# A change to a kernel

A Trainium2 kernel in raw Bass. Each change is traced through the code before it is run; then its result is given, and at the end why.

## The inputs

From the reference program:

~~~python
D_MODEL = 1024
BATCH = 1
SEQ = 128
DEPTH = 2
DEC_BATCH = 1
DEC_SEQ = 256
PAST_LEN = 128
GRID_W = 64
HA = 4
DHA = 64
A_W = HA * 2 * DHA
POOL_WINDOWS = (2, 4, 8, 16)
POOL_G = 4
POOL_GC = 128
POOL_W = POOL_G * POOL_GC
HC = 8
KVC = 2
REPC = HC // KVC
DHC = 64
WINDOW = 128
C_W = HC * DHC
N_BRANCH = 3
BRANCH_W = 512
QBLK = 128
SPLITS = (A_W, A_W, A_W, POOL_W, C_W, KVC * DHC, KVC * DHC)
IN_W = sum(SPLITS)
ROPE_BASE = 10000.0
ROT_HALF = 32
D_FF = 2816
N_EXP = 8
TOP_K = 2
D_FF_E = 1408
N_DENSE = (DEPTH + 1) // 2
N_MOE = DEPTH // 2
EPS = 1e-6
NEG_INF = -1e30
kernel_name = "hybrid_diffusion_prefix_step"
F32 = jnp.float32
_drawn_inputs = setup_inputs
def setup_inputs(seed: int = 0) -> dict:
    key = jax.random.key(seed)
    ks = iter(jax.random.split(key, 40))
    def nrm(shape, scale=1.0):
        return jax.random.normal(next(ks), shape, F32) * scale
    def gain(shape):
        return 1.0 + nrm(shape, 0.05)
    D = D_MODEL
    return {
        "x_prompt": nrm((BATCH, SEQ, D)),
        "x_sample": nrm((DEC_BATCH, DEC_SEQ, D)),
        "cache_diff_k": nrm((DEC_BATCH, DEPTH, PAST_LEN, HA, 2, DHA)),
        "cache_diff_v": nrm((DEC_BATCH, DEPTH, PAST_LEN, HA, 2 * DHA)),
        "cache_win_k": nrm((DEC_BATCH, DEPTH, PAST_LEN, KVC, DHC)),
        "cache_win_v": nrm((DEC_BATCH, DEPTH, PAST_LEN, KVC, DHC)),
        "c": nrm((DEC_BATCH, D)),
        "c_ctx": nrm((D,)),
        "w_ada": nrm((DEPTH, D, 6 * D), 0.5 * D ** -0.5),
        "b_ada": nrm((DEPTH, 6 * D), 0.01),
        "norm1_g": gain((DEPTH, D)),
        "norm2_g": gain((DEPTH, D)),
        "w_in": nrm((DEPTH, D, IN_W), D ** -0.5),
        "w_gate": nrm((DEPTH, D, N_BRANCH * D), D ** -0.5),
        "lam_p": nrm((DEPTH, 4, DHA), 0.1),
        "subln_g": gain((DEPTH, 2 * DHA)),
        "w_pool": nrm((DEPTH, POOL_G, POOL_GC, POOL_GC), POOL_GC ** -0.5),
        "pool_scale": gain((DEPTH, POOL_W)),
        "sink": nrm((DEPTH, HC), 0.5),
        "w_branch": nrm((DEPTH, N_BRANCH, BRANCH_W, D), BRANCH_W ** -0.5),
        "w_out": nrm((DEPTH, D, D), D ** -0.5),
        "w_ff_gate": nrm((N_DENSE, D, D_FF), D ** -0.5),
        "w_ff_up": nrm((N_DENSE, D, D_FF), D ** -0.5),
        "w_ff_down": nrm((N_DENSE, D_FF, D), D_FF ** -0.5),
        "w_router": nrm((N_MOE, D, N_EXP), D ** -0.5),
        "w_ex_gate": nrm((N_MOE, N_EXP, D, D_FF_E), D ** -0.5),
        "w_ex_up": nrm((N_MOE, N_EXP, D, D_FF_E), D ** -0.5),
        "w_ex_down": nrm((N_MOE, N_EXP, D_FF_E, D), D_FF_E ** -0.5),
        "final_g": gain((D,)),
    }
def setup_inputs(seed=0):
    import zlib
    import numpy as np
    out = dict(_drawn_inputs(seed))
    spreads = {}
    factors = {'cache_win_k': 3.122,
     'cache_win_v': 3.073,
     'b_ada': 2.898,
     'subln_g': 4.454,
     'pool_scale': 4.079,
     'sink': 22.681,
     'norm2_g': 2.674}
    for name, (base, spread) in spreads.items():
        noise = np.random.default_rng([zlib.crc32(name.encode()), seed]).standard_normal(out[name].shape)
        drawn = base * np.exp(spread * noise) if base else spread * noise
        out[name] = __import__('jax').numpy.asarray(drawn.astype(out[name].dtype))
    for name, factor in factors.items():
        out[name] = (out[name] * factor).astype(out[name].dtype)
    return out
~~~

## The kernel

This version passes the check below. Parts that the changes do not touch are left out, as marked.

~~~python
import math
from contextlib import ExitStack
import numpy as np
import concourse.bass as bass
from concourse import mybir
F32 = mybir.dt.float32
F32R = mybir.dt.float32r
ALU = mybir.AluOpType
ACT = mybir.ActivationFunctionType
X = mybir.AxisListType.X
P = 128
D = 1024
KD = D // P
DEPTH = 2
BLK = 3
T = BLK * P
GRID_W = 64
HA, DHA = 4, 64
HC, KVC, DHC = 8, 2, 64
# ... lines 20 to 29 left out
N_EXP = 8
N_HALF = D_FF // F_U
MAX_TASKS = N_EXP + (2 * T - 1) // (P + 1)
RING = 3
SLOT = 16 * P
# ... lines 35 to 40 left out
MRAW = 6
# ... lines 42 to 49 left out
ADA_SLOTS = (8, 4, 8, 7, 6, 6)
ADA_FROM = (0, 8, 12, 26, 36, 42, 20, 33)
GAP1, GAP2 = 6, 7
GAP_SLOTS = {GAP1: 6, GAP2: 3}
# ... lines 54 to 65 left out
SQS = (0, 1, 1 + N_HALF, 2 + N_HALF)
SQ0 = (0, BLK, BLK + 5 * N_HALF, BLK + 5 + 5 * N_HALF)
# ... lines 68 to 74 left out
SH1, SC1, G1, SH2, SC2, G2 = (8 * i for i in range(6))
def shape_constants():
    ident = np.eye(P, dtype=np.float32)
# ... lines 78 to 103 left out
    before = (q[:, None] < q[None, :]).astype(np.float32)
# ... lines 105 to 108 left out
C_MASK, C_ROPE, C_TRI, C_POOL = 128, 384, 512, 576
POOL_COLS = 4 * (T + 2 * P)
C_SLOT = C_POOL + POOL_COLS
SLOT_COLS = 2 * P + BLK
def prefix_step_kernel(nc, a, outs, const):
    y_prompt, y_sample, new_dk, new_dv, new_wk, new_wv = outs
    ctx = ExitStack()
    with ctx:
        top = [(nc.sbuf_base + 31) // 32 * 32]
        sb_end = nc.sbuf_base + nc.sbuf_bytes_remaining
        def at(name, cols, offset, dt=F32, shape=None):
            return nc.alloc_sbuf_tensor_at(name, [P] + list(shape or [cols]), dt, offset=offset)
        def place(name, shape, dt=F32):
            n = int(np.prod(shape)) * 4
            t = nc.alloc_sbuf_tensor_at(name, [P] + list(shape), dt, offset=top[0])
            top[0] += (n + 31) // 32 * 32
            return t
        def sem(name):
            return ctx.enter_context(nc.semaphore(name))
# ... lines 128 to 131 left out
        xT_at = top[0]
        xT = place("xT", [KD, T])
        hhi_at = top[0]
        hhi = place("hhi", [KD, T], F32R)
        hlo_at = top[0]
        hlo = place("hlo", [KD, T], F32R)
        scratch_at = top[0]
        macc = place("macc", [KD, T])
        gbuf_at = top[0]
        gbuf = place("gbuf", [4, T])
        oraw_at = top[0]
        oraw = place("oraw", [4, T])
        ohi_at = top[0]
        ohi = place("ohi", [4, T], F32R)
        olo_at = top[0]
        olo = place("olo", [4, T], F32R)
        rcol = place("rcol", [2, BLK])
        cst = place("cst", [C_POOL])
        ones = place("ones", [P])
        epsc = place("epsc", [1])
        wpool = place("wpool", [4, P])
        wrout = place("wrout", [KD, 32])
        selz = place("selz", [7 * N_EXP])
# ... lines 155 to 160 stand in the diff
        amul = place("amul", [DEPTH, 2, KD, 2])
        subg = place("subg", [DEPTH])
        sinkr = place("sinkr", [DEPTH, HC])
        lamp = place("lamp", [DEPTH, 2])
# ... lines 165 to 168 left out
        posx = place("posx", [BLK, N_EXP])
# ... lines 170 to 176 left out
        shared = top[0]
# ... lines 178 to 207 left out
        hidlo = at("hidlo", KF * T, shared + KF * T * 4, F32R, [KF, T])
        sil = at("sil", 2 * T, shared + 2 * KF * T * 4, shape=[2, T])
        val = at("val", 2 * T, shared + 2 * KF * T * 4 + 3072, shape=[2, T])
# ... lines 211 to 217 stand in the diff
        xgl = at("xgl", D, moe_at + 4 * D, F32R, [KD, P])
        xrow = at("xrow", D, moe_at + 8 * D)
        ymax = at("ymax", BLK * D, xT_at, shape=[BLK, D])
        ymin = at("ymin", BLK * D, scratch_at, shape=[BLK, D])
        esil = at("esil", 512, oraw_at)
        lrow = at("lrow", T, oraw_at)
# ... lines 224 to 229 stand in the diff
        owner = at("owner", NQ * N_EXP, gbuf_at + 1536, shape=[NQ, N_EXP])
        by_task = at("by_task", BLK * NQ * N_EXP, gbuf_at + 1536 + 4 * NQ * N_EXP, shape=[BLK, NQ, N_EXP])
        slotc_at = gbuf_at + 1536 + 4 * (BLK + 1) * NQ * N_EXP
        slotc = at("slotc", SLOT_COLS, slotc_at)
# ... lines 234 to 239 left out
        ssum = at("ssum", 2 * T, olo_at + 3072, shape=[2, T])
# ... lines 241 to 245 left out
        ident = cst[:, 0:P]
# ... lines 247 to 249 left out
        ps = ctx.enter_context(nc.psum_tensor("ps", [P, 8, 512], F32))
# ... lines 251 to 260 left out
        res_done, half_done, down_m = sem("res_done"), sem("half_done"), sem("down_m")
        rstd_ready, rms_bc = sem("rstd_ready"), sem("rms_bc")
        init_in, ones_set = sem("init_in"), sem("ones_set")
        x_tr, x_ev, v_tr, v_ev = sem("x_tr"), sem("x_ev"), sem("v_tr"), sem("v_ev")
        sil_zeroed, silc_ready, pick_ready = sem("sil_zeroed"), sem("silc_ready"), sem("pick_ready")
        sqs_done, mod_done = sem("sqs_done"), sem("mod_done")
        sq_done, ssq_done, xn_done, hf_done = sem("sq_done"), sem("ssq_done"), sem("xn_done"), sem("hf_done")
# ... lines 268 to 271 left out
        layer_in = [sem(f"layer_in{l}") for l in range(DEPTH)]
# ... lines 273 to 282 left out
        merge_top = sem("merge_top")
# ... lines 284 to 290 stand in the diff
        xr_in, xg_tr, xgh_done, xg_ready = sem("xr_in"), sem("xg_tr"), sem("xgh_done"), sem("xg_ready")
        token_part = sem("token_part")
        half_rows, half_high = sem("half_rows"), sem("half_high")
# ... lines 294 to 300 left out
        sil_done, hid_done, unit_done = sem("sil_done"), sem("hid_done"), sem("unit_done")
# ... lines 302 to 307 stand in the diff
        lam_done, lam_sums, chain_p = sem("lam_done"), sem("lam_sums"), sem("chain_p")
        rt_sub, rt_exp, wrout_in = sem("rt_sub"), sem("rt_exp"), sem("wrout_in")
# ... lines 310 to 377 left out
        def _(sp):
# ... lines 379 to 496 left out
            last = sp.value_load(tasks[0:1, NQ:NQ + 1], min_val=N_EXP - 1, max_val=MAX_TASKS - 1)
# ... lines 498 to 512 left out
        def _(pool):
# ... lines 514 to 533 left out
            pool.wait_ge(sil_zeroed, 2)
            pool.dma_start(wrout[:, :, 0:N_EXP], a["w_router"][0].rearrange("(k p) e -> p k e", p=P)).then_inc(wrout_in, 16)
            pool.wait_ge(res_done, 8)
            for half in range(2):
                pool.dma_start(yd.rearrange("(t p) d -> p t d", p=P)[:, :, 512 * half:512 * half + 512],
                               cst[:, 0:512].unsqueeze(1).to_broadcast([P, MAX_TASKS, 512])).then_inc(yd_out, 16)
            pool.wait_ge(unit_done, 8 + 8 * N_HALF)
            pool.wait_ge(gap_done, sum(GAP_SLOTS.values()))
# ... lines 542 to 551 stand in the diff
                               ).then_inc(rows_in, 16)
            pool.dma_start(rows[:, 2, :], a["final_g"].rearrange("(o d) -> o d", o=1).to_broadcast([P, D])
                           ).then_inc(rows_in, 16)
            def gather(n, col):
                pool.indirect_dma_start(xrow[:, :], None, h2d, bass.IndirectOffsetOnAxis(ap=idxi[:, col:col + 1], axis=0)
                                        ).then_inc(xr_in, 16)
            def store(q):
# ... lines 559 to 565 stand in the diff
            with pool.Fori(0, last) as q:
# ... lines 567 to 572 left out
            pool.wait_ge(yd_out, last * 16 + 32)
# ... lines 574 to 581 left out
        def _(pe):
# ... lines 583 to 588 left out
            def ada_product(phase, i):
                n, last, bank = ada_slot(phase, i), ADA_SLOTS[phase] - 1, 7
                if phase == 0:
                    i, last = i % 2, 1
# ... lines 593 to 599 left out
            def gap_product(phase, i):
                last = GAP_SLOTS[phase] - 1
# ... lines 602 to 626 left out
            def mean_squares(i):
                parts = [ssum[:, 0, :], macc[:, 6, :], macc[:, 7, :]]
                if i == 2:
                    parts[1:1] = [ssum[:, 1, :], macc[:, 4, :], macc[:, 5, :]]
                for n, part in enumerate(parts):
                    left = len(parts) - n
                    if n == 0:
                        pe.wait_ge(sqs_done, SQS[i])
                    elif left <= 4:
                        pe.wait_ge(sq_done, SQ0[i] + (3 if left > 2 else 6 - left))
                    for b in range(BLK):
                        t = slice(b * P, (b + 1) * P)
                        mm = pe.matmul(ps[:, sum_bank(i) + b, 0:1], part[:, t], ones[:, 0:1], start=(n == 0), stop=(left == 1))
                mm.then_inc(ssq_done, 1)
# ... lines 641 to 658 stand in the diff
                mm.then_inc(x2_tr, 1)
# ... lines 660 to 853 left out
            def head_squares(l):
                pe.wait_ge(osq_done, l + 1)
                for h in range(4):
                    g = slice(32 * h, 32 * h + 32)
                    mm = pe.matmul(ps[g, 4, 0:T], ones[:, 0:32], osq[:, h, :], start=True, stop=True,
                                   tile_position=(0, 32 * h))
# ... lines 860 to 931 left out
            def out_projection(l):
# ... lines 933 to 947 left out
                for j in range(2, 4):
                    n = out_slot(l, j)
# ... lines 950 to 981 stand in the diff
                for c in range(1, 4):
                    mm = pe.matmul(ps[:, 6, 0:32], ones[:, :], selz[:, 24 - 8 * c:56 - 8 * c], start=False, stop=(c == 3))
# ... lines 984 to 994 stand in the diff
            def slots_of(n):
                pe.wait_ge(gat_ready, n)
                pe.matmul(ps[:, 7, 0:1], gat[:, 0, :], ones[:, 0:1], start=True, stop=True).then_inc(idx_mm, 1)
# ... lines 998 to 1008 left out
            def expert_task(q, more):
# ... lines 1010 to 1070 left out
            def experts():
                first_rows()
                pe.wait_ge(pos_ready, 1)
                last = pe.value_load(tasks[0:1, NQ:NQ + 1], min_val=N_EXP - 1, max_val=MAX_TASKS - 1)
# ... lines 1075 to 1160 left out
            for l in range(DEPTH):
# ... lines 1162 to 1166 left out
                branch(l, 1)
# ... lines 1168 to 1175 stand in the diff
                    experts()
        @block.scalar
        def _(act):
# ... lines 1179 to 1220 left out
            def square(m0, m1):
                act.activation(macc[:, m0:m1, :], xT[:, m0:m1, :], ACT.Square).then_inc(sq_done, 1)
            def root(i):
                if i == 0:
                    act.wait_ge(sq_done, BLK)
                else:
                    act.wait_ge(ssq_done, i)
                sums = ps[:, sum_bank(i):sum_bank(i) + BLK, 0] if i else rcol[:, 1, :]
                act.activation(rcol[:, 0, :], sums, ACT.Sqrt, scale=1.0 / D, bias=epsc[:, 0:1]).then_inc(rms_done, 1)
            def residual_turned(b):
                act.wait_ge(x2_tr, b + 1)
                act.activation(xtok2[:, b, :], ps[:, 2 * b:2 * b + 2, :].rearrange("p a c -> p (a c)"), copy).then_inc(x2_ev, 1)
            def modulate(i):
# ... lines 1234 to 1241 stand in the diff
                            hi(win_turn(0, 1))
                        if p == 3:
                            hi(win_turn(0, 2))
                            act.activation(lamp[:, :, :], lamp[:, :, :], ACT.Exp).then_inc(v_ev, 1)
                        if p:
                            ada_group(p)
                        act.wait_ge(mods_ready, p + 1)
                    single = p == 0 and i in (1, 2)
                    if single:
                        act.wait_ge(mod_done, 4 * i + 1)
                        act.activation(hhi[:, 0, :], macc[:, 0, :], copy).then_inc(first_high, 1)
                    act.wait_ge(xn_done, 4 * i + p + 1)
                    k = 2 * p + single
                    for v, t in ((0, slice(P, T)), (1, slice(0, P))):
                        act.activation(macc[:, k, t], macc[:, k, t], ACT.Identity,
                                       scale=amul[:, l, which, k, v:v + 1],
# ... lines 1258 to 1266 stand in the diff
                    ada_end((GAP1, GAP2)[i - 1])
# ... lines 1268 to 1296 left out
            def turned_evac(l, ti):
# ... lines 1298 to 1300 left out
                if b1 > b0 + 1:
                    dst, scale = (qTA, DHA ** -0.5) if ti == 1 else (qTC, DHC ** -0.5)
# ... lines 1303 to 1333 left out
            def attention(l, kind):
                st0, it0, phase = 24 * l + 12 * kind, 24 * l + 12 * kind, 2 + 2 * l + kind
                def exps(t):
# ... lines 1337 to 1341 left out
                    for m in range(2):
                        x = act.activation(ebuf[:, p, m, k], ps[:, 2 * p + m, c], ACT.Exp,
                                           bias=small[:, p, m:m + 1], accum_out=small[:, p, 2 + m:3 + m])
# ... lines 1345 to 1430 left out
            def expert_task(q, more):
                n0 = UNITS_AT[1]
                for s in range(E_UNIT):
                    if s and (more or s + 2 < E_UNIT):
                        expert_hi(s + 2, q)
                    if s in (2, 6, 10):
                        c = s // 4
                        act.wait_ge(mm_done, q * E_UNIT + (n0 + s))
                        act.wait_ge(val_done, q * 3 + (c + 3))
                        act.activation(esil[:, 0:CHUNKS[c]], ps[:, 2 * (c % 2), 0:CHUNKS[c]], ACT.Silu).then_inc(esil_done, 1)
# ... lines 1441 to 1446 stand in the diff
                        gathered(q + 2, q * E_UNIT + (n0 + E_GU))
                    if s == E_UNIT - 3 and not more:
                        act.wait_ge(choice_tr, 1)
                        act.activation(gat[:, :, :].rearrange("p b c -> p (b c)"), ps[:, 7, 0:T], copy).then_inc(choice_ready, 1)
                        act.wait_ge(row_ready, 1)
                        for b in (1, 2, 0):
                            act.wait_ge(ymin_in[b], 16)
                            act.activation(ymin[:, b, :], ymin[:, b, :], ACT.Identity, scale=wrow[:, 0, b:b + 1]
                                           ).then_inc(ymin_scaled, 1)
                if more:
                    expert_hi(E_UNIT + 2, q)
                act.wait_ge(mm_done, q * E_UNIT + (n0 + E_UNIT))
                act.wait_ge(yd_out, q * 16 + 32)
                act.activation(ysb[:, 0:512], ps[:, 4, :], copy).then_inc(ya_ev, 1)
            def experts():
                act.activation(fin[:, 1, 0:1], epsc[:, :], copy).then_inc(ya_ev, 1)
# ... lines 1463 to 1473 stand in the diff
                    expert_task(q, True)
                expert_task(last, False)
                act.activation(fin[:, 1, 0:1], epsc[:, :], ACT.Sqrt)
                for b in range(BLK):
                    act.wait_ge(fin_x, b + 1)
                    act.activation(ysq[:, :], xtok2[:, b, :], ACT.Square, accum_out=fin[:, 0, b:b + 1]).then_inc(fin_sq, 1)
# ... lines 1480 to 1517 left out
            for l in range(DEPTH):
# ... lines 1519 to 1554 left out
                for half in range(2):
                    k = slice(4 * half, 4 * half + 4)
                    act.wait_ge(mm_done, gate_slot(l, 2, 1, 1) + 1)
                    act.wait_ge(merge_done, 6 * l + 5 + half)
                    act.activation(hhi[:, k, :], macc[:, k, :], copy, scale=0.5).then_inc(mh_done, 1)
# ... lines 1560 to 1566 stand in the diff
                        hi(out_slot(l, j + 2))
                    if j:
                        act.wait_ge(res_done, 8 * l + 2 * j)
                        square(2 * j - 2, 2 * j)
                table(ACT.Sqrt)
# ... lines 1572 to 1591 stand in the diff
        def _(dve):
            count = [0]
            def link(ins):
                count[0] += 1
                ins.then_inc(chain_v, 1)
                dve.wait_ge(chain_v, count[0])
            def lo(n):
# ... lines 1599 to 1601 left out
                dve.tensor_tensor(wlo[:, n % RING, :], raw[:, n % RING, :], whi[:, n % RING, :].bitcast(F32),
                                  ALU.subtract).then_inc(lo_done, 1)
# ... lines 1604 to 1610 left out
            def reciprocal_root(i):
                dve.wait_ge(rms_done, i + 1)
                dve.reciprocal(rcol[:, 1, :], rcol[:, 0, :]).then_inc(rstd_ready, 1)
            def scaled(i, p):
                dve.wait_ge(rms_bc, i + 1)
                ch = slice(2 * p, 2 * p + 2)
# ... lines 1617 to 1625 left out
            def first_channel(i):
# ... lines 1627 to 1632 left out
                x.then_inc(mod_done, 1)
                dve.tensor_tensor(macc[:, 1, :], xT[:, 1, :], ps[:, 6, 0:T], ALU.mult).then_inc(xn_done, 1)
                dve.wait_ge(first_high, i)
                dve.tensor_tensor(hlo[:, 0, :], macc[:, 0, :], hhi[:, 0, :].bitcast(F32), ALU.subtract).then_inc(first_ready, 1)
            def h_low(i, p):
                k = slice(2 * p + (p == 0 and i in (1, 2)), 2 * p + 2)
                dve.wait_ge(hf_done, 4 * i + p + 1)
                dve.tensor_tensor(hlo[:, k, :], macc[:, k, :], hhi[:, k, :].bitcast(F32), ALU.subtract).then_inc(h_ready, 1)
            def normalise(i):
                for p in range(4):
                    if p == 0 and i in (1, 2):
                        first_channel(i)
# ... lines 1645 to 1654 stand in the diff
                m = mods[:, l, c0:c1]
# ... lines 1656 to 1664 left out
            def first_modulations(g):
                dve.wait_ge(ada_read, g + 1)
                ch = slice(2 * g, 2 * g + 2)
# ... lines 1668 to 1805 left out
            def residual(l, n, j):
                for c in range(2):
# ... lines 1808 to 1812 left out
                    for v, t in ((0, slice(P, T)), (1, slice(0, P))):
# ... lines 1814 to 1824 stand in the diff
                gt, eq = (rcmp[:, i].rearrange("p b (e j) -> p b e j", e=8) for i in range(2))
                first_wins = tri.rearrange("p (e j) -> p e j", e=8).unsqueeze(1).to_broadcast(pairs)
# ... lines 1827 to 1832 left out
                link(dve.tensor_reduce(mx, lg, X, ALU.max))
                dve.tensor_tensor(lg, lg, mx.unsqueeze(2).to_broadcast([P, BLK, 8]), ALU.subtract).then_inc(rt_sub, 1)
# ... lines 1835 to 1842 stand in the diff
                link(dve.tensor_scalar(count, ps[:, 6, 24:32], 2 * P + 0.5, None, ALU.is_gt))
# ... lines 1844 to 1859 left out
                link(dve.tensor_tensor(base, slotc[:, P:P + NQ], base, ALU.subtract))
                link(dve.tensor_scalar(base, base, float(P), 1.0, ALU.mult, ALU.add))
# ... lines 1862 to 1867 stand in the diff
                link(x)
                link(dve.tensor_reduce(posq[:, :, :], by_task[:, :, :, :], X, ALU.add))
                link(dve.tensor_tensor(posq[:, :, :], posq[:, :, :], base.unsqueeze(1).to_broadcast([P, BLK, NQ]),
                                       ALU.subtract))
# ... lines 1872 to 1879 stand in the diff
                dve.wait_ge(rt_exp, 1)
# ... lines 1881 to 1911 left out
            def token_matrix(pos, q):
# ... lines 1913 to 1917 left out
                dve.tensor_tensor(gat[:, 0, :], gat[:, 0, :], gat[:, 1, :], ALU.add).then_inc(token_part, 1)
                dve.wait_ge(token_part, 2 * q + 2)
                dve.tensor_tensor(gat[:, 0, :], gat[:, 0, :], gat[:, 2, :], ALU.add).then_inc(gat_ready, 1)
# ... lines 1921 to 1923 left out
            def gathered_low(n):
# ... lines 1925 to 1935 stand in the diff
                dve.tensor_tensor(wlo[:, m % RING, 0:E_USED[m]], mraw[m % MRAW][:, 0:E_USED[m]],
                                  whi[:, m % RING, 0:E_USED[m]].bitcast(F32), ALU.subtract).then_inc(lo_done, 1)
            def expert_task(q, more):
                n0 = UNITS_AT[1]
                for s in range(E_UNIT):
# ... lines 1941 to 1948 left out
                    if s in (6, 10, 14):
                        c = (s - 6) // 4
                        dve.wait_ge(ehh_done, q * 3 + (c + 1))
                        k = slice(4 * c, 4 * c + CHUNKS[c] // P)
# ... lines 1953 to 1958 stand in the diff
                    if s == 6 and more:
# ... lines 1960 to 1978 left out
                dve.tensor_copy(ysb[:, 512:D], ps[:, 5, :]).then_inc(yv_ev, 1)
# ... lines 1980 to 1986 stand in the diff
                    link(dve.tensor_tensor(ymin[:, b, :], y, rows[:, 1 if b == 0 else 0, :], ALU.mult))
                    return dve.tensor_tensor(xtok2[:, b, :], xtok2[:, b, :], ymin[:, b, :], ALU.add)
# ... lines 1989 to 1992 left out
                def scaled(b):
                    dve.wait_ge(fin_std, b + 1)
# ... lines 1995 to 2001 stand in the diff
                    from_rows(b)
# ... lines 2003 to 2005 left out
            def units():
                n0 = UNITS_AT[0]
                for u in range(N_HALF):
                    def unit_lo(s):
                        used = len(DOWN[s - GU]) * D if GU <= s < UNIT else SLOT
                        dve.wait_ge(hi_done, u * UNIT + split_count(n0 + s + 1))
                        dve.tensor_tensor(wlo[:, s % RING, 0:used], raw[:, s % RING, 0:used],
                                          whi[:, s % RING, 0:used].bitcast(F32), ALU.subtract).then_inc(lo_done, 1)
# ... lines 2014 to 2025 left out
                    for m in range(KD):
# ... lines 2027 to 2036 left out
                        if m == 4:
                            dve.wait_ge(sq_done, u * 5 + (SQ0[1] + 7))
                            dve.tensor_tensor(ssum[:, :, :], macc[:, 0:2, :], macc[:, 2:4, :], ALU.add).then_inc(sqs_done, 1)
            dve.memset(rope_t[:, :, :], 0.0).then_inc(unit_done, 8)
# ... lines 2041 to 2046 stand in the diff
                dve.wait_ge(x_tr, b + 1)
                dve.tensor_copy(xT[:, :, b * P:(b + 1) * P],
# ... lines 2049 to 2051 left out
            for l in range(DEPTH):
# ... lines 2053 to 2088 left out
                for j in range(4):
# ... lines 2090 to 2093 left out
                    if j == 2:
                        first_sum(SQ0[2 * l + 1])
# ... lines 2096 to 2104 stand in the diff
                    units()
# ... lines 2106 to 2130 left out
~~~

## The check

Each version is built for the chip and then run in the instruction-level simulator with its race detector on. The run must end, and the outputs must be finite and agree with the reference within bounds. A version can fail by a data race, a semaphore race, a deadlock, NaN or inf, wrong values, a read of memory that it has not written, or a refusal by the build. The simulator fills memory that was never written with NaN and refuses most reads of bytes that still belong to an earlier tile.

## Change 1, to the kernel above

~~~diff
--- before.py
+++ after.py
@@ -155,6 +155,7 @@
         cols = place("cols", [DEPTH, R_END])
         sil32 = place("sil32", [KD, 62])
         pick = place("pick", [32])
+        onec = place("onec", [32])
         adarow = place("adarow", [256])
         turned = place("turned", [DEPTH, N_ADA, 2])
         mods = place("mods", [DEPTH, N_ADA, 2])
@@ -211,7 +212,14 @@
         mraw = [raw[:, j, :] for j in range(RING)] + [
             at(f"mraw{j}", SLOT, shared + 4 * SLOT * j)[:, :] for j in range(MRAW - RING)]
         rows = at("rows", 3 * D, shared + 4 * SLOT * (MRAW - RING), shape=[3, D])
-        h2tok = at("h2tok", BLK * D, hhi_at, shape=[BLK, D])
+        h2tok = at("h2tok", BLK * D, xT_at, shape=[BLK, D])
+        shrow = at("shrow", 2 * D, ohi_at, shape=[2, D])
+        modrow = at("modrow", 512, oraw_at)
+        over_at = shared + 4 * SLOT * (MRAW - RING) + 12 * D
+        murow = at("murow", 2 * D, over_at, shape=[2, D])
+        wr2 = at("wr2", 2 * KD * 32, over_at + 8 * D, shape=[2, KD, 32])
+        assert over_at + 8 * D + 8 * KD * 32 <= top[0] and ohi_at + 8 * D <= olo_at + 3072
+        hmod = at("hmod", D, scratch_at, shape=[KD, P])
         xtok2 = at("xtok2", BLK * D, hlo_at, shape=[BLK, D])
         moe_at = hhi_at
         xgh = at("xgh", D, moe_at, F32R, [KD, P])
@@ -224,6 +232,11 @@
         ysq = at("ysq", D, oraw_at + 5632)
         evalu = at("evalu", 512, oraw_at + 2048)
         gat = at("gat", T, oraw_at + 4096, shape=[BLK, P])
+        slot1 = at("slot1", P, oraw_at + 2048)
+        shrt = at("shrt", 2, oraw_at + 3328)
+        prompt = at("prompt", P, oraw_at + 2560)
+        shlog = at("shlog", 2 * N_EXP, oraw_at + 3072, shape=[2, N_EXP])
+        shdiff = at("shdiff", KD, oraw_at + 3200)
         ehh = at("ehh", KF * P, oraw_at + 5632, F32R, [KF, P])
         ehl = at("ehl", KF * P, oraw_at + 5632 + 4 * KF * P, F32R, [KF, P])
         NQ = MAX_TASKS + 2
@@ -284,7 +297,8 @@
         mh_done, merged_ready = sem("mh_done"), sem("merged_ready")
         rt_done, sel_ready = sem("rt_done"), sem("sel_ready")
         mraw_in = [sem(f"mraw_in{j}") for j in range(MRAW)]
-        h2_tr, h2_ev, h2_out, slotc_in, pos_mm = sem("h2_tr"), sem("h2_ev"), sem("h2_out"), sem("slotc_in"), sem("pos_mm")
+        h2_rows, h2_out, slotc_in, pos_mm = sem("h2_rows"), sem("h2_out"), sem("slotc_in"), sem("pos_mm")
+        wr2_ready, sh_mm, half_mod, h_mod = sem("wr2_ready"), sem("sh_mm"), sem("half_mod"), sem("h_mod")
         x2_tr, x2_ev, g2_tr, g2_ready = sem("x2_tr"), sem("x2_ev"), sem("g2_tr"), sem("g2_ready")
         g2_out, rows_in, rt_rows, lrow_ready = sem("g2_out"), sem("rows_in"), sem("rt_rows"), sem("lrow_ready")
         pos_ready, gat_ready, idx_mm, idx_ready = sem("pos_ready"), sem("gat_ready"), sem("idx_mm"), sem("idx_ready")
@@ -302,6 +316,7 @@
         y_out = sem("y_out")
         h2d = nc.dram_tensor("h2d", [T, D], F32).ap()
         g2d = nc.dram_tensor("g2d", [KD, 2 * P], F32).ap()
+        m2d = nc.dram_tensor("m2d", [KD, 4 * P], F32).ap()
         yd = nc.dram_tensor("yd", [MAX_TASKS * P, D], F32).ap()
         chain_v, chain_u, chain_m = sem("chain_v"), sem("chain_u"), sem("chain_m")
         rms_done, orms_done = sem("rms_done"), sem("orms_done")
@@ -542,10 +557,19 @@
             layer_loads(1)
             pool.wait_ge(merge_done, 6 * DEPTH)
             pool.dma_start(slotc[:, :], const[:, C_SLOT:C_SLOT + SLOT_COLS]).then_inc(slotc_in, 16)
-            pool.wait_ge(g2_ready, 1)
+            pool.wait_ge(g2_ready, 2)
+            pool.dma_start(m2d, modrow[0:KD, :]).then_inc(g2_out, 16)
             pool.dma_start(g2d, adarow[0:KD, :]).then_inc(g2_out, 16)
             pool.wait_ge(o_ready, 3 * DEPTH)
-            pool.wait_ge(g2_out, 16)
+            pool.wait_ge(g2_out, 32)
+            for i in (2, 3, 0, 1):
+                pool.dma_start((shrow if i < 2 else murow)[:, i % 2, :].rearrange("p (k c) -> p k c", k=KD),
+                               m2d.rearrange("(o k) (i c) -> i o k c", o=1, i=4)[i].to_broadcast([P, KD, P])
+                               ).then_inc(rows_in, 16)
+            pool.wait_ge(rows_in, 16 * 4)
+            pool.dma_start(h2d[0:P, :], shrow[:, 1, :]).then_inc(h2_out, 16)
+            pool.dma_start(h2d[P:T, :].rearrange("(b p) d -> p b d", p=P),
+                           shrow[:, 0, :].unsqueeze(1).to_broadcast([P, 2, D])).then_inc(h2_out, 16)
             for v in range(2):
                 pool.dma_start(rows[:, v, :].rearrange("p (k c) -> p k c", k=KD),
                                g2d.rearrange("(o k) (v c) -> v o k c", o=1, v=2)[v].to_broadcast([P, KD, P])
@@ -559,7 +583,10 @@
                 pool.wait_ge(ya_ev, q + 2)
                 pool.wait_ge(yv_ev, q + 2)
                 pool.dma_start(yd[bass.ds(q * P, P), :], ysb[:, :]).then_inc(yd_out, 16)
-            pool.wait_ge(h2_out, 16)
+            pool.wait_ge(h2_out, 32)
+            pool.wait_ge(h2_rows, BLK)
+            pool.dma_start(h2d.rearrange("(b p) d -> p b d", p=P), h2tok[:, :, :], accum_op=ALU.add).then_inc(h2_out, 16)
+            pool.wait_ge(h2_out, 48)
             pool.wait_ge(yd_out, 32)
             pool.wait_ge(pos_ready, 1)
             last = pool.value_load(tasks[0:1, NQ:NQ + 1], min_val=N_EXP - 1, max_val=MAX_TASKS - 1)
@@ -641,18 +668,11 @@
                 gap = {1: GAP1, 2: GAP2}.get(i)
                 if gap:
                     gap_product(gap, 0)
-                if i == 3:
-                    residual_turned(0)
                 spread(i)
                 if gap:
                     for n in range(1, GAP_SLOTS[gap]):
                         gap_product(gap, n)
-                if i == 3:
-                    for b in (1, 2):
-                        residual_turned(b)
             def residual_turned(b):
-                if b == 0:
-                    pe.wait_ge(res_done, 16)
                 for k in range(KD):
                     mm = pe.transpose(ps[:, 2 * b + k // 4, (k % 4) * P:(k % 4 + 1) * P],
                                       xT[:, k, b * P:(b + 1) * P], ident)
@@ -950,32 +970,62 @@
                     if l == 1 and j == 2:
                         pe.wait_ge(merge_done, 6 * DEPTH)
                         for v in range(2):
+                            pe.transpose(ps[0:KD, 6, v * P:(v + 1) * P], mods[:, 1, SH2:SH2 + KD, v], ident)
+                            pe.transpose(ps[0:KD, 6, (2 + v) * P:(3 + v) * P], amul[:, 1, 1, :, v], ident)
                             mm = pe.transpose(ps[0:KD, 7, v * P:(v + 1) * P], mods[:, 1, G2:G2 + KD, v], ident)
                         mm.then_inc(g2_tr, 1)
+                        pe.wait_ge(wrout_in, 16)
+                        for k in range(KD):
+                            g = 32 * (k % 4)
+                            mm = pe.matmul(ps[g:g + 32, 5, 0:2], wrout[:, k, :], mods[:, 1, SH2 + k, :], start=(k < 4),
+                                           stop=(k >= 4), tile_position=(0, g))
+                        mm.then_inc(sh_mm, 1)
+                    if l == 1 and j == 3:
+                        pe.wait_ge(g2_ready, 3)
+                        for v in range(2):
+                            mm = pe.matmul(ps[:, 6, v * N_EXP:(v + 1) * N_EXP], shrt[:, v:v + 1].to_broadcast([P, P]),
+                                           pick[:, 0:N_EXP], start=True, stop=True)
+                        mm.then_inc(sh_mm, 1)
                     pe.wait_ge(lo_done, split_count(n + 1))
                     pe.wait_ge(res_done, 8 * l + 2 * (j - 1))
                     wide(l, n, slot(n, KD), (hhi, hlo))
             def router():
-                pe.wait_ge(wrout_in, 16)
-                for k in range(KD):
-                    if k % 2 == 0:
-                        pe.wait_ge(chain_m, 8 * 3 + k + 2)
-                        pe.wait_ge(mod_done, 4 * 3 + k // 2 + 1)
+                def raw_logits(k):
                     g = 32 * (k % 4)
-                    mm = pe.matmul(ps[g:g + 32, 7, 0:T], wrout[:, k, :], macc[:, k, :], start=(k < 4), stop=(k >= 4),
-                                   tile_position=(0, g))
-                mm.then_inc(rt_rows, 1)
-                pe.wait_ge(lrow_ready, 1)
+                    for v, t in ((0, slice(P, T)), (1, slice(0, P))):
+                        mm = pe.matmul(ps[g:g + 32, 7, t], wr2[:, v, k, :], xT[:, k, t], start=(k < 4 and v == 0),
+                                       stop=(k in (6, 7) and v == 1),
+                                       tile_position=(0, g))
+                    return mm
+                def squares(part, g, last=False):
+                    return pe.matmul(ps[g:g + 32, 7, 0:T], onec[:, :], part, start=False, stop=last, tile_position=(0, g))
+                pe.wait_ge(wr2_ready, 1)
+                pe.wait_ge(res_done, 14)
+                for k in range(4):
+                    raw_logits(k)
+                for k in (4, 5):
+                    raw_logits(k)
+                pe.wait_ge(res_done, 15)
+                raw_logits(6)
+                pe.wait_ge(sqs_done, SQS[3])
+                squares(ssum[:, 0, :], 0)
+                pe.wait_ge(sq_done, SQ0[3] + 4)
+                squares(macc[:, 6, :], 32, True)
+                pe.wait_ge(res_done, 16)
+                raw_logits(7)
+                pe.wait_ge(sq_done, SQ0[3] + 5)
+                squares(macc[:, 7, :], 0, True).then_inc(rt_rows, 1)
                 for b in range(BLK):
-                    mm = pe.matmul(ps[:, 7, T + b * N_EXP:T + (b + 1) * N_EXP], lrow[:, b * P:(b + 1) * P], pick[:, 0:N_EXP],
-                                   start=True, stop=True)
-                mm.then_inc(rt_done, 1)
-                for b in range(BLK):
-                    pe.wait_ge(x2_ev, b + 1)
-                    for k in range(KD):
-                        mm = pe.transpose(ps[:, 2 * b + k // 4, (k % 4) * P:(k % 4 + 1) * P],
-                                          macc[:, k, b * P:(b + 1) * P], ident)
-                    mm.then_inc(h2_tr, 1)
+                    if b == 1:
+                        pe.wait_ge(lrow_ready, 1)
+                        for c in range(BLK):
+                            mm = pe.matmul(ps[:, 7, T + c * 9:T + (c + 1) * 9], lrow[:, c * P:(c + 1) * P], pick[:, 0:9],
+                                           start=True, stop=True)
+                        mm.then_inc(rt_done, 1)
+                    if b == 2:
+                        pe.wait_ge(wr2_ready, 2)
+                    residual_turned(b)
+                pe.matmul(ps[:, 6, :], ident, cst[:, 0:512], start=True, stop=True)
                 pe.wait_ge(sel_ready, 1)
                 pe.wait_ge(slotc_in, 16)
                 pe.matmul(ps[:, 6, 0:32], slotc[:, 0:P], selz[:, 24:56], start=True, stop=False)
@@ -984,11 +1034,12 @@
                 mm.then_inc(pos_mm, 1)
             def first_rows():
                 pe.wait_ge(gat_ready, 1)
-                pe.wait_ge(h2_ev, BLK)
+                pe.wait_ge(x2_ev, BLK)
+                pe.matmul(ps[:, 4, 0:P], ones[:, :], prompt[:, :], start=True, stop=True)
                 for k in range(KD):
                     for b in range(BLK):
-                        mm = pe.matmul(ps[:, 2 + k // 4, (k % 4) * P:(k % 4 + 1) * P], h2tok[:, b, k * P:(k + 1) * P],
-                                       gat[:, b, :], start=(b == 0), stop=(b == BLK - 1))
+                        mm = pe.matmul(ps[:, (2 if b else 0) + k // 4, (k % 4) * P:(k % 4 + 1) * P],
+                                       xtok2[:, b, k * P:(k + 1) * P], gat[:, b, :], start=(b < 2), stop=(b != 1))
                     if k == 3:
                         mm.then_inc(half_rows, 1)
                 mm.then_inc(xg_tr, 1)
@@ -1168,8 +1219,8 @@
                 attention(l, 1)
                 branch(l, 2)
                 out_projection(l)
-                mean_squares(2 * l + 1)
                 if l == 0:
+                    mean_squares(1)
                     units()
                 else:
                     router()
@@ -1234,8 +1285,6 @@
                 l, which = i // 2, i % 2
                 sh = (SH1, SH2)[which]
                 for p in range(4):
-                    if i == 3 and p < 2:
-                        residual_turned(p)
                     if i == 0:
                         if p == 1:
                             hi_part(1)
@@ -1258,9 +1307,8 @@
                                        bias=mods[:, l, sh + k, v:v + 1]).then_inc(chain_m, 1)
                     act.wait_ge(chain_m, 8 * i + 2 * p + 2)
                     act.wait_ge(mod_done, 4 * i + p + 1)
-                    if i < 3:
-                        ch = slice(k, 2 * p + 2)
-                        act.activation(hhi[:, ch, :], macc[:, ch, :], copy).then_inc(hf_done, 1)
+                    ch = slice(k, 2 * p + 2)
+                    act.activation(hhi[:, ch, :], macc[:, ch, :], copy).then_inc(hf_done, 1)
                     if i in (1, 2) and p == 1:
                         ada_rows((GAP1, GAP2)[i - 1])
                 if i in (1, 2):
@@ -1441,6 +1489,7 @@
                     if s in (6, 10, 14):
                         c = (s - 6) // 4
                         act.wait_ge(ht_done, q * 3 + (c + 1))
+                        act.wait_ge(h2_out, 32)
                         act.activation(ehh[:, 4 * c:4 * c + CHUNKS[c] // P, :].rearrange("p k c -> p (k c)"),
                                        ps[:, 6 + c % 2, 0:CHUNKS[c]], copy).then_inc(ehh_done, 1)
                     if s == 13 and more:
@@ -1463,11 +1512,14 @@
                 act.wait_ge(rt_sub, 1)
                 act.activation(rsm[:, :, 8:16], rsm[:, :, 8:16], ACT.Exp).then_inc(rt_exp, 1)
                 expert_hi(2, 0)
-                act.wait_ge(h2_out, 16)
                 for h in range(2):
                     act.wait_ge((half_rows, xg_tr)[h], 1)
-                    act.activation(xgh[:, 4 * h:4 * h + 4, :].rearrange("p k c -> p (k c)"), ps[:, 2 + h, :], copy
-                                   ).then_inc(half_high, 1)
+                    for k in range(4 * h, 4 * h + 4):
+                        act.activation(hmod[:, k, :], ps[:, 2 + h, (k % 4) * P:(k % 4 + 1) * P], ACT.Identity,
+                                       scale=amul[:, 1, 1, k, 0:1], bias=mods[:, 1, SH2 + k, 0:1]).then_inc(half_mod, 1)
+                for h in range(2):
+                    act.wait_ge(h_mod, h + 1)
+                    act.activation(xgh[:, 4 * h:4 * h + 4, :], hmod[:, 4 * h:4 * h + 4, :], copy).then_inc(half_high, 1)
                 act.wait_ge(pos_ready, 1)
                 last = act.value_load(tasks[0:1, NQ:NQ + 1], min_val=N_EXP - 1, max_val=MAX_TASKS - 1)
                 with act.Fori(0, last) as q:
@@ -1560,7 +1612,10 @@
                 for j in range(4):
                     if l == 1 and j == 2:
                         act.wait_ge(g2_tr, 1)
+                        act.activation(modrow[0:KD, :], ps[0:KD, 6, :], copy).then_inc(g2_ready, 1)
                         act.activation(adarow[0:KD, :], ps[0:KD, 7, 0:2 * P], copy).then_inc(g2_ready, 1)
+                        act.wait_ge(sh_mm, 1)
+                        act.activation(shrt[:, :], ps[:, 5, 0:2], copy).then_inc(g2_ready, 1)
                     if l == 1 and j >= 2:
                         expert_hi(j - 2, 0)
                     else:
@@ -1572,20 +1627,18 @@
                 for m in (6, 7):
                     act.wait_ge(res_done, 8 * l + m + 1)
                     square(m, m + 1)
-                root(2 * l + 1)
-                modulate(2 * l + 1)
                 if l == 0:
+                    root(1)
+                    modulate(1)
                     units()
                 else:
-                    residual_turned(2)
                     act.wait_ge(rt_rows, 1)
+                    act.wait_ge(g2_out, 32)
                     act.activation(lrow[:, :], ps[:, 7, 0:T], copy).then_inc(lrow_ready, 1)
+                    act.wait_ge(rt_done, 1)
+                    act.activation(rcol[:, 0, :], ps[:, 7, T + 8:T + 35:9], ACT.Sqrt, scale=1.0 / D, bias=epsc[:, 0:1]).then_inc(rms_done, 1)
                     for b in range(BLK):
-                        act.wait_ge(h2_tr, b + 1)
-                        act.activation(h2tok[:, b, :], ps[:, 2 * b:2 * b + 2, :].rearrange("p a c -> p (a c)"), copy
-                                       ).then_inc(h2_ev, 1)
-                    act.wait_ge(h2_ev, BLK)
-                    act.dma_start(h2d.rearrange("(b p) d -> p b d", p=P), h2tok[:, :, :]).then_inc(h2_out, 16)
+                        residual_turned(b)
                     experts()
             act.wait_ge(kv_out, 16 * 4 * DEPTH)
         @block.vector
@@ -1645,10 +1698,9 @@
                         continue
                     scaled(i, p)
                     shifted(i, p)
-                    if i < 3 and p:
+                    if p:
                         h_low(i, p - 1)
-                if i < 3:
-                    h_low(i, 3)
+                h_low(i, 3)
             def modulations(l, c0, c1, norms, read):
                 dve.wait_ge(ada_read, read)
                 b = cols[:, l, R_BADA + c0:R_BADA + c1].unsqueeze(2).to_broadcast([P, c1 - c0, 2])
@@ -1814,11 +1866,25 @@
                         x = dve.scalar_tensor_tensor(xT[:, m, t], ps[:, 2 * gate_pair(l, n) + c, t], mods[:, l, G1 + m, v:v + 1],
                                                      xT[:, m, t], ALU.mult, ALU.add)
                     x.then_inc(res_done, 1)
+            def router_weights():
+                dve.wait_ge(wrout_in, 16)
+                for v in range(2):
+                    x = dve.tensor_tensor(wr2[:, v], wrout[:, :, :], amul[:, 1, 1, :, v:v + 1].to_broadcast([P, KD, 32]), ALU.mult)
+                x.then_inc(wr2_ready, 1)
+                dve.wait_ge(slotc_in, 16)
+                dve.tensor_scalar(slot1[:, :], slotc[:, P:2 * P], 1.0, None, ALU.add)
+                link(dve.tensor_tensor(shdiff[:, :], mods[:, 1, SH2:SH2 + KD, 1], mods[:, 1, SH2:SH2 + KD, 0], ALU.subtract))
             def router():
+                reciprocal_root(3)
+                dve.wait_ge(rstd_ready, 2 * DEPTH)
+                dve.wait_ge(wr2_ready, 2)
                 dve.wait_ge(rt_done, 1)
                 lg, ex = rsm[:, :, 8:16], rsm[:, :, 8:16]
                 sel = selz[:, 24:48].rearrange("p (b e) -> p b e", b=BLK)
-                link(dve.tensor_copy(lg, ps[:, 7, T:T + BLK * 8].rearrange("p (b e) -> p b e", b=BLK)))
+                for b in range(BLK):
+                    x = dve.scalar_tensor_tensor(lg[:, b, :], ps[:, 7, T + b * 9:T + b * 9 + 8], rcol[:, 1, b:b + 1],
+                                                 shlog[:, int(b == 0), :], ALU.mult, ALU.add)
+                link(x)
                 mx = small[:, 0, 0:BLK]
                 pairs = [P, BLK, 8, 8]
                 mine, other = lg.unsqueeze(3).to_broadcast(pairs), lg.unsqueeze(2).to_broadcast(pairs)
@@ -1835,8 +1901,9 @@
                 dve.wait_ge(pos_mm, 1)
                 pos = ps[:, 6, 0:BLK * 8].rearrange("p (b e) -> p b e", b=BLK)
                 link(dve.scalar_tensor_tensor(posx[:, :, :], pos, 1.0, sel, ALU.add, ALU.mult))
+                dve.tensor_scalar(prompt[:, :], slot1[:, :], posx[:, 0, 0:1], None, ALU.is_equal)
                 for b in range(BLK):
-                    x = dve.tensor_scalar(gat[:, b, :], slotc[:, P:2 * P], 1.0, posx[:, b, 0:1], ALU.add, ALU.is_equal)
+                    x = dve.tensor_scalar(gat[:, b, :], slot1[:, :], posx[:, b, 0:1], rcol[:, 1, b:b + 1], ALU.is_equal, ALU.mult)
                 x.then_inc(gat_ready, 1)
                 count, first, behind = tk[:, 0, 0:8], tk[:, 1, 0:8], tk[:, 2, 0:8]
                 link(dve.tensor_scalar(tk[:, 3, 0:8], ps[:, 6, 24:32], P + 0.5, None, ALU.is_gt))
@@ -1862,6 +1929,7 @@
                 link(dve.tensor_scalar(tk[:, 3, 0:1], tk[:, 2, 7:8], -1.0, None, ALU.add))
                 dve.tensor_copy(tasks[:, 0:NQ], tk[:, 5, :])
                 dve.tensor_copy(tasks[:, NQ:NQ + 1], tk[:, 3, 0:1]).then_inc(pos_ready, 1)
+                first_modulated(0)
                 for b in range(BLK):
                     x = dve.tensor_tensor(by_task[:, b], owner[:, :, :], posx[:, b, :].unsqueeze(1).to_broadcast([P, NQ, 8]),
                                           ALU.mult)
@@ -1872,8 +1940,9 @@
                 dve.memset(fin[:, 0, 0:1], 0.0).then_inc(val_done, 3)
                 dve.memset(fin[:, 0, 1:2], 0.0).then_inc(ehid_done, 3)
                 dve.memset(fin[:, 0, 2:3], 0.0).then_inc(yv_ev, 1)
-                for h in range(2):
-                    first_low(h)
+                first_low(0)
+                first_modulated(1)
+                first_low(1)
             def shares():
                 ex, mx = rsm[:, :, 8:16], small[:, 0, 0:BLK]
                 sel = selz[:, 24:48].rearrange("p (b e) -> p b e", b=BLK)
@@ -1925,11 +1994,27 @@
                 dve.wait_ge(xgh_done, n - 1)
                 dve.tensor_tensor(xgl[:, :, :].rearrange("p k c -> p (k c)"), ps[:, 2:4, :].rearrange("p a c -> p (a c)"),
                                   xgh[:, :, :].rearrange("p k c -> p (k c)").bitcast(F32), ALU.subtract).then_inc(xg_ready, 2)
+            def first_modulated(h):
+                dve.wait_ge(half_mod, 4 * h + 4)
+                ks = range(4 * h, 4 * h + 4)
+                for k in ks:
+                    x = dve.scalar_tensor_tensor(hmod[:, k, :], ps[:, h, (k % 4) * P:(k % 4 + 1) * P], amul[:, 1, 1, k, 1:2],
+                                                 hmod[:, k, :], ALU.mult, ALU.add)
+                link(x)
+                for k in ks:
+                    x = dve.scalar_tensor_tensor(hmod[:, k, :], ps[:, 4, 0:P], shdiff[:, k:k + 1], hmod[:, k, :], ALU.mult, ALU.add)
+                x.then_inc(h_mod, 1)
             def first_low(h):
                 dve.wait_ge(half_high, h + 1)
                 k = slice(4 * h, 4 * h + 4)
-                dve.tensor_tensor(xgl[:, k, :].rearrange("p k c -> p (k c)"), ps[:, 2 + h, :],
-                                  xgh[:, k, :].rearrange("p k c -> p (k c)").bitcast(F32), ALU.subtract).then_inc(xg_ready, 1)
+                dve.tensor_tensor(xgl[:, k, :], hmod[:, k, :], xgh[:, k, :].bitcast(F32), ALU.subtract).then_inc(xg_ready, 1)
+            def normed_rows(b):
+                if b == 0:
+                    dve.wait_ge(rows_in, 16 * 7)
+                    dve.wait_ge(x2_tr, BLK)
+                dve.wait_ge(x2_ev, b + 1)
+                dve.scalar_tensor_tensor(h2tok[:, b, :], xtok2[:, b, :], rcol[:, 1, b:b + 1], murow[:, int(b == 0), :],
+                                         ALU.mult, ALU.mult).then_inc(h2_rows, 1)
             def expert_lo(s, q):
                 m = s % E_UNIT
                 dve.wait_ge(hi_done, q * E_UNIT + split_count(UNITS_AT[1] + s + 1))
@@ -1953,6 +2038,8 @@
                         dve.tensor_tensor(ehl[:, k, :].rearrange("p k c -> p (k c)"), ps[:, 6 + c % 2, 0:CHUNKS[c]],
                                           ehh[:, k, :].rearrange("p k c -> p (k c)").bitcast(F32), ALU.subtract
                                           ).then_inc(ehid_done, 1)
+                    if s in (3, 4, 5) and isinstance(q, int):
+                        normed_rows(s - 3)
                     if s == 2 and more:
                         dve.wait_ge(xg_tr, q + 1)
                         token_matrix(lambda b: posq[:, b, bass.ds(q + 1, 1)], q)
@@ -1980,7 +2067,8 @@
             def experts():
                 dve.wait_ge(pos_ready, 1)
                 last = dve.value_load(tasks[0:1, NQ:NQ + 1], min_val=N_EXP - 1, max_val=MAX_TASKS - 1)
-                with dve.Fori(0, last) as q:
+                expert_task(0, True)
+                with dve.Fori(1, last) as q:
                     expert_task(q, True)
                 expert_task(last, False)
                 def gated(b, y):
@@ -1995,7 +2083,7 @@
                     link(dve.reciprocal(fin[:, 1, b:b + 1], fin[:, 1, b:b + 1]))
                     dve.scalar_tensor_tensor(xtok2[:, b, :], xtok2[:, b, :], fin[:, 1, b:b + 1], rows[:, 2, :],
                                              ALU.mult, ALU.mult).then_inc(fin_y, 1)
-                dve.wait_ge(rows_in, 48)
+                dve.wait_ge(rows_in, 16 * 7)
                 dve.wait_ge(others_sum, 3)
                 link(gated(0, ymax[:, 0, :]))
                 for b in range(BLK):
@@ -2041,6 +2129,9 @@
             dve.memset(sil32[:, :, :], 0.0).then_inc(sil_zeroed, 1)
             dve.memset(wrout[:, :, :], 0.0).then_inc(sil_zeroed, 1)
             dve.memset(selz[:, :], 0.0)
+            dve.memset(onec[:, :], 0.0).then_inc(sil_zeroed, 1)
+            dve.wait_ge(sil_zeroed, 3)
+            dve.memset(onec[:, 8:9], 1.0)
             dve.wait_ge(const_in, 16)
             dve.tensor_reduce(pick[:, :], ident.rearrange("p (j v) -> p v j", v=32), X, ALU.add).then_inc(pick_ready, 1)
             for b in range(BLK):
@@ -2096,9 +2187,15 @@
                     if j == 3:
                         second_sum(SQ0[2 * l + 1])
                     residual(l, out_slot(l, j), j)
-                reciprocal_root(2 * l + 1)
-                normalise(2 * l + 1)
+                    if l == 1 and j == 1:
+                        router_weights()
+                    if l == 1 and j == 2:
+                        dve.wait_ge(sh_mm, 2)
+                        dve.tensor_copy(shlog[:, :, :], ps[:, 6, 0:2 * N_EXP].rearrange("p (v e) -> p v e", v=2)
+                                        ).then_inc(wr2_ready, 1)
                 if l == 0:
+                    reciprocal_root(1)
+                    normalise(1)
                     modulations(0, 5 * KD, N_ADA, (), ada_turn(GAP1))
                     modulations(1, 0, 2 * KD, (0,), ada_turn(GAP1))
                 if l == 0:
~~~

### Trace

1. Hunks in order.
- `onec` (32 columns) is placed.
- `h2tok` moves to `xT_at`; `shrow`, `modrow`, `murow`, `wr2`, `hmod` are overlays.
- `slot1`, `shrt`, `prompt`, `shlog`, `shdiff` lie in oraw bytes 2048 to 3336.
- Semaphores `h2_rows`, `wr2_ready`, `sh_mm`, `half_mod`, `h_mod` and DRAM `m2d` are new.
- Pool fills `m2d`, the broadcasts and `h2d`, then adds `h2tok` by an accumulating DMA.
- PE drops the third mean-square and spread, adds transposes into bank 6 and shift products into banks 5 and 6, and puts raw logits plus squares in bank 7.
- Act drops root/modulate 3 and the h2 evacuation, and adds `modrow`, `shrt`, Sqrt and `hmod`.
- DVE adds `router_weights`, `first_modulated` and `normed_rows`, and peels task 0.

2. `onec`: is the third `sil_zeroed` increment harmful? Pool waits for 2. DVE increments in order (sil32, wrout, onec), so 2 still covers `wrout`. DVE waits for 3 before setting column 8. PE reads `onec` only after `sqs_done`, a much later DVE increment.

3. Bank 7 logits. For k<4, v=0 has `start` and writes columns 128..383 of quadrant g. v=1 has no start and writes 0..127, where the bits are now clear, so it overwrites. k=4..7 accumulate. The Trainium skill's PSUM page says `first_mm` clears the bank across the written quadrants, and each of the four quadrants gets exactly one such clear. The squares have start=False and land on columns already set: quadrant 0 takes `ssum` and `macc[7]`, quadrant 1 takes `macc[6]`. Only weight column 8 is one, so row g+8 gains the sums and rows 0..7 gain zero. `wr2` rows 8..31 are zero because `wrout` was zeroed.

4. Waits there: `mean_squares(3)` would have waited for SQS[3], then SQ0[3]+4 and +5, and the new code uses the same numbers. `res_done` waits 14, 15, 16 cover chunks 0..5, 6, 7. The old `res_done` 16 wait in `residual_turned` went away, but the router waits for 16 before any turned block.

5. Row sums: `pick[:, 0:9]` adds rows equal modulo 32. Outputs are columns 384..410. The Sqrt reads `T+8:T+35:9`, which is 392, 401, 410, three values for `rcol[:, 0, :]`. Can Act and DVE meet in bank 7? DVE first runs `reciprocal_root(3)`, waiting for `rms_done` 4. Increments come from roots 0..2 plus the new Sqrt, so Act's read is complete. `rstd_ready` reaches 4 = 2*DEPTH. No collision.

6. Shift logits. Bank 5 gets `wrout^T * mods` for both v. Act copies it to `shrt`, `g2_ready` 3. PE at j=3 waits for 3, multiplies broadcast `shrt` with `pick`, and `sh_mm` becomes 2. DVE, after residual j=2, waits for that. PE reaches j=3 after the j=2 product, which DVE no longer holds up, so there is no cycle.
Is bank 5 free at j=2? `gate_pair` is left out. The wait `res_done, 8 * l + 2 * (j - 1)` means product j reuses the banks of j-2, so two pairs are in play; which ones is not printed. Nothing printed puts bank 5 in one.

7. Bank 6: Act reads `modrow`'s source before `g2_ready` 3, and PE then writes columns 0..15. DVE reads them and raises `wr2_ready` to 2. PE waits for 2 before block 2 and the full-bank `ident` product. Bank 7's `adarow` read is also closed by `g2_ready` 3.

8. Pool. `g2_ready` 2 covers `modrow` and `adarow`. `g2_out` 32 is the total of both stores, so no partial count can meet it. Four broadcasts give `rows_in` 64, waited in full; two gate rows and `final_g` make 112 = 16*7, the DVE wait. `m2d` order is shift v0, v1, scale v0, v1, matching `shrow` for i<2 and `murow` otherwise. `h2d[0:P]` gets v=1 (prompt), the rest v=0. The adding DMA waits for `h2_out` 32 and `h2_rows` 3, issued from Pool as accumulation requires, and gathers wait for 48.

9. Does that deadlock? `h2_rows` comes from DVE task 0 at s=3,4,5. Those need `rows_in` 112 (already issued by Pool), and `x2_tr` 3 and `x2_ev` 3, both before first rows. The next token's gather is needed only later in task 0. `Fori(1, last)` has last at least 7. Only q=0 is a Python int, so the rows are written once.

10. Overlays. `shrow` on ohi/olo: Pool waited for `merge_done` 12, so the branch products are read; it ends at olo+2048, below `ssum` at +3072. `ehh` overlaps it from oraw+5632, and Act waits for `h2_out` 32. `modrow` and `lrow` share bytes; Act waits for `g2_out` 32. `evalu` covers `slot1`..`shrt`; its first write is in task 0, after DVE's uses and after `half_mod` 8, which follows `xg_tr` and PE's `prompt` read. `h2tok` on xT: DVE waits for `x2_tr` 3. `xgh` no longer shares bytes with `h2tok`, so its removed `h2_out` wait is not owed. `murow`/`wr2` lie beyond `rows` in `shared`; the attention buffers there are left out.

11. First rows. `gat` is the selection times rstd. Banks 2,3 hold blocks 1 and 2, banks 0,1 block 0, bank 4 the prompt indicator broadcast by `ones`. `start=(b<2), stop=(b!=1)` gives correct groups. The result a0*x + s0 + a1*xp + (s1-s0)*prompt is the needed modulation. Unused slots hold s0, finite.
Could PE write bank 1 or 4 for task 0 while DVE still reads in `first_modulated(1)`? `xg_ready` 1 arrives before it. Act's `2 * (c % 2)` with `mm_done` n0+2 suggests slots 0 and 1 are the gate in bank 0; bank 0 was read before `xg_ready` 1. PE's own wait lines are left out. Slot 1 needs channels 4..7, hence `xg_ready` 2, by which time banks 1 and 4 are read.

12. `hmod` covers macc 0..2. The last reads are DVE's sums, before `sqs_done`, which PE awaited; Act follows `half_rows`. DVE links between its two update loops, and `h_mod` precedes Act's rounding.

13. Operands: `scalar_tensor_tensor` takes one PSUM tensor each time. Pointer scalars are all fp32. GpSimd touches no PSUM. `amul[:, 1, 1]` is read earlier than before; its writer is left out.

14. Weighing: every printed edge closes. The riskiest access is DVE's read of banks 1 and 4 in `first_modulated(1)` beside PE's task 0, closed by `first_low(1)` raising `xg_ready` to 2. Residual doubt sits in bank 5 and the unseen overlays in `shared` and oraw. The forecast is a pass.

Verdict before the run: it passes the check (chance of passing: 73 in 100).

### Result

The version passed the check.

## Why change 1 passed

A near version failed with a semaphore race:

~~~text
SemaphoreRace: Pool (I-1045) waits for semaphore $201 rows_in >= 64, which can be met by Pool (I-1037) (incremented it to 16), Pool (I-1038) (incremented it to 32), Pool (I-1039) (incremented it to 48), Pool (I-1040) (incremented it to 64) and also by Pool (I-1040) (incremented it to 64), Pool (I-1041) (incremented it to 80), Pool (I-1042) (incremented it to 96), Pool (I-1043) (incremented it to 112): on hardware the wait may pass after either.
~~~

From that version to this one:

~~~diff
--- before.py
+++ after.py
@@ -567,4 +567,8 @@
                                m2d.rearrange("(o k) (i c) -> i o k c", o=1, i=4)[i].to_broadcast([P, KD, P])
                                ).then_inc(rows_in, 16)
+            pool.wait_ge(rows_in, 16 * 4)
+            pool.dma_start(h2d[0:P, :], shrow[:, 1, :]).then_inc(h2_out, 16)
+            pool.dma_start(h2d[P:T, :].rearrange("(b p) d -> p b d", p=P),
+                           shrow[:, 0, :].unsqueeze(1).to_broadcast([P, 2, D])).then_inc(h2_out, 16)
             for v in range(2):
                 pool.dma_start(rows[:, v, :].rearrange("p (k c) -> p k c", k=KD),
@@ -580,8 +584,4 @@
                 pool.wait_ge(yv_ev, q + 2)
                 pool.dma_start(yd[bass.ds(q * P, P), :], ysb[:, :]).then_inc(yd_out, 16)
-            pool.wait_ge(rows_in, 16 * 4)
-            pool.dma_start(h2d[0:P, :], shrow[:, 1, :]).then_inc(h2_out, 16)
-            pool.dma_start(h2d[P:T, :].rearrange("(b p) d -> p b d", p=P),
-                           shrow[:, 0, :].unsqueeze(1).to_broadcast([P, 2, D])).then_inc(h2_out, 16)
             pool.wait_ge(h2_out, 32)
             pool.wait_ge(h2_rows, BLK)
~~~

The easiest place to break is Pool's use of `rows_in`. Four broadcasts from `m2d` fill `murow` and `shrow`, bringing the semaphore to 64. Two gate-row broadcasts and `final_g` then raise it to 112. The store `h2d[0:P, :]` from `shrow[:, 1, :]`, and the one after it, read `shrow`, which the third and fourth of the first four fill.

Here `pool.wait_ge(rows_in, 16 * 4)` stands directly behind those four and before the `for v in range(2)` loop. When Pool waits, only 64 has been issued, so the value can come from nothing but the four. DVE's later waits ask for `16 * 7`, the total.

The near version had the same wait and both stores below `def store(q)`, after all seven DMAs were issued. Its message names the result: `rows_in >= 64` can be met by I-1037 to I-1040, and also by I-1040 to I-1043. The rule comes from the message. The DMA skill page gives the chip's side: several DMAs in flight on one semaphore let a later one's early completions fill the count. The store could then read `shrow` before it had landed. Moving the wait, together with its two stores, is the whole difference.

The other new counts close too: `g2_out` 32 is a total, and `h2_out` is waited at 32 before the accumulating DMA is issued and at 48 before the gathers. On a chip: not run.

The trace in hindsight. Step 8 decided it: "Four broadcasts give `rows_in` 64, waited in full". The counts 64 and 112 are right, but it does not say that the wait precedes the three later DMAs, which is the point the near version fails on.

Step 10 is false in "`ehh` overlaps it from oraw+5632": `ehh` starts there, but `shrow` starts at `ohi_at`, oraw+6144, so the shared bytes begin at 6144. The closing wait, `act.wait_ge(h2_out, 32)`, is right. Step 13 says that `scalar_tensor_tensor` takes "one PSUM tensor each time"; it should say at most one, since the call in `normed_rows` reads only SBUF.

Left-out lines or a guess carried bank 5 in step 6, the attention buffers in step 10, the slot-to-bank order in step 11 and the writer of `amul` in step 13. The pass settles these for the simulator only.

To carry over. When a change adds DMAs to a semaphore that later DMAs also raise, check that each wait for a partial total stands before the next DMA on that semaphore is issued, or that this DMA is ordered after the increments that the wait counts.
